# A change to a kernel

A Trainium2 kernel in Tile. Each change is traced through the code before it is run; then its result is given, and at the end why.

## The inputs

From the reference program:

~~~python
D_MODEL = 1024
BATCH = 1
SEQ = 512
DEPTH = 2
N_MIXERS = 2
EPS = 1e-6
LRU_WIDTH = 1280
LRU_BLOCKS = 10
LRU_BLOCK_W = LRU_WIDTH // LRU_BLOCKS
LRU_CONV = 4
LRU_C = 8.0
N_HEADS = 16
HEAD_DIM = 64
N_KV = 4
GROUP = N_HEADS // N_KV
N_BRANCH = 3
CMP_BLOCK = 32
CMP_STRIDE = 16
CMP_HIDDEN = 256
SEL_BLOCK = 64
N_SELECT = 8
WINDOW = 512
Q_BLOCK = 64
FORCED_BONUS = 1e4
NEG = -1e30
Q_COLS = N_HEADS * HEAD_DIM
KV_COLS = 2 * N_KV * HEAD_DIM
NSA_IN = Q_COLS + N_BRANCH * KV_COLS + N_BRANCH * N_HEADS
D_FF = 3072
FFN_CONV = 3
kernel_name = "hybrid_rglru_nsa_convffn"
_drawn_inputs = setup_inputs
def setup_inputs(seed: int = 0) -> dict:
    key = jax.random.key(seed)
    ks = iter(jax.random.split(key, 32))
    n_a = len(range(0, DEPTH, N_MIXERS))
    n_b = len(range(1, DEPTH, N_MIXERS))
    def nrm(shape, scale):
        return jax.random.normal(next(ks), shape, jnp.float32) * scale
    def gain(shape):
        return 1.0 + nrm(shape, 0.05)
    x = nrm((BATCH, SEQ, D_MODEL), 1.0)
    lru_norm_g = gain((n_a, D_MODEL))
    lru_w_in = nrm((n_a, D_MODEL, 2 * LRU_WIDTH), D_MODEL ** -0.5)
    lru_conv_w = nrm((n_a, LRU_CONV, LRU_WIDTH), LRU_CONV ** -0.5)
    lru_conv_b = nrm((n_a, LRU_WIDTH), 0.02)
    lru_gate_w = nrm((n_a, 2, LRU_BLOCKS, LRU_BLOCK_W, LRU_BLOCK_W), LRU_BLOCK_W ** -0.5)
    lru_gate_b = nrm((n_a, 2, LRU_WIDTH), 0.1)
    a_c = jax.random.uniform(next(ks), (n_a, LRU_WIDTH), jnp.float32, 0.9, 0.999)
    s = a_c ** (1.0 / LRU_C)
    lru_a_param = jnp.log(s) - jnp.log1p(-s)
    lru_w_out = nrm((n_a, LRU_WIDTH, D_MODEL), LRU_WIDTH ** -0.5)
    nsa_norm_g = gain((n_b, D_MODEL))
    nsa_w_in = nrm((n_b, D_MODEL, NSA_IN), D_MODEL ** -0.5)
    nsa_cmp_pos = nrm((n_b, 2, CMP_BLOCK, HEAD_DIM), 0.1)
    nsa_cmp_w1 = nrm((n_b, 2, CMP_BLOCK * HEAD_DIM, CMP_HIDDEN), (CMP_BLOCK * HEAD_DIM) ** -0.5)
    nsa_cmp_b1 = nrm((n_b, 2, CMP_HIDDEN), 0.02)
    nsa_cmp_w2 = nrm((n_b, 2, CMP_HIDDEN, HEAD_DIM), CMP_HIDDEN ** -0.5)
    nsa_w_out = nrm((n_b, Q_COLS, D_MODEL), Q_COLS ** -0.5)
    ffn_norm_g = gain((DEPTH, D_MODEL))
    ffn_w_in = nrm((DEPTH, D_MODEL, 2 * D_FF), D_MODEL ** -0.5)
    ffn_conv_w = nrm((DEPTH, FFN_CONV, D_FF), FFN_CONV ** -0.5)
    ffn_conv_b = nrm((DEPTH, D_FF), 0.02)
    ffn_w_out = nrm((DEPTH, D_FF, D_MODEL), D_FF ** -0.5)
    final_norm_g = gain((D_MODEL,))
    return {"x": x, "lru_norm_g": lru_norm_g, "lru_w_in": lru_w_in, "lru_conv_w": lru_conv_w,
            "lru_conv_b": lru_conv_b, "lru_gate_w": lru_gate_w, "lru_gate_b": lru_gate_b,
            "lru_a_param": lru_a_param, "lru_w_out": lru_w_out, "nsa_norm_g": nsa_norm_g,
            "nsa_w_in": nsa_w_in, "nsa_cmp_pos": nsa_cmp_pos, "nsa_cmp_w1": nsa_cmp_w1,
            "nsa_cmp_b1": nsa_cmp_b1, "nsa_cmp_w2": nsa_cmp_w2, "nsa_w_out": nsa_w_out,
            "ffn_norm_g": ffn_norm_g, "ffn_w_in": ffn_w_in, "ffn_conv_w": ffn_conv_w,
            "ffn_conv_b": ffn_conv_b, "ffn_w_out": ffn_w_out, "final_norm_g": final_norm_g}
def setup_inputs(seed=0):
    import zlib
    import numpy as np
    out = dict(_drawn_inputs(seed))
    spreads = {}
    factors = {'lru_gate_b': 3.014, 'nsa_norm_g': 2.73, 'nsa_cmp_b1': 8.0, 'ffn_conv_b': 3.863}
    for name, (base, spread) in spreads.items():
        noise = np.random.default_rng([zlib.crc32(name.encode()), seed]).standard_normal(out[name].shape)
        drawn = base * np.exp(spread * noise) if base else spread * noise
        out[name] = __import__('jax').numpy.asarray(drawn.astype(out[name].dtype))
    for name, factor in factors.items():
        out[name] = (out[name] * factor).astype(out[name].dtype)
    return out
~~~

## The kernel

This version passes the check below. Parts that the changes do not touch are left out, as marked.

~~~python
from contextlib import ExitStack
import numpy as np
import concourse.bass as bass
import concourse.bacc as bacc
import concourse.tile as tile
from concourse import mybir
from concourse.bass_utils import run_bass_kernel_spmd
F32 = mybir.dt.float32
F32R = mybir.dt.float32r
AF = mybir.ActivationFunctionType
ALU = mybir.AluOpType
AX = mybir.AxisListType
NEG = -1e30
NT = 512
KD = 8
NB = 10
NF = 24
DMA = 3
SSQ = (1, 1, 1, 1)
GB = 2
# ... lines 21 to 30 left out
LAT_V = (0.8, 1.6, 2.5)
# ... lines 32 to 35 left out
EVAC = 0.72
# ... lines 37 to 62 left out
P_FW, P_FB = 120, 264
P_B1, P_POS = 312, 316
P_END = 380
C_ID, C_D, C_DC, C_SC, C_ROW, C_ONE, C_SL = 0, 128, 640, 768, 776, 777, 778
C_END = 794
def constants():
    c = np.zeros((128, C_END), np.float32)
    p = np.arange(128)[:, None]
    c[:, C_ID:C_ID + 128] = np.eye(128)
    d = np.arange(512)[None] - 384 - p
    c[:, C_D:C_D + 512] = np.where(d <= 0, d, NEG)
    for i in range(4):
        t = 128 * i + p
        j = np.arange(32)[None]
        dd = np.where((16 * j + 31 <= t) & (j < 31), 16 * j + 15.5 - t, NEG)
# ... lines 78 to 81 left out
    c[:, C_ROW] = np.arange(128) >= 31
    c[:, C_ONE] = 1.0
    c[:, C_SL:C_SL + 16] = SLOPE
    return c
class Trunk:
    def __init__(self, ctx, tc, a, stages):
        self.ctx, self.tc, self.a, self.stages = ctx, tc, a, stages
        self.nc = tc.nc
        nc = self.nc
        self.T, self.V, self.S, self.G = nc.tensor, nc.vector, nc.scalar, nc.gpsimd
        ep = lambda **k: ctx.enter_context(tc.tile_pool(**k))
        self.cp = ep(name="cp", bufs=1)
        self.wp = ep(name="wp", bufs=2)
        self.np_ = ep(name="np", bufs=2)
        self.pp = ep(name="pp", bufs=1, space=bass.MemoryType.PSUM)
    def ring(self, *banks):
        banks = list(banks)
        def new():
            banks.append(banks.pop(0))
            return self.pp.tile([128, NT], F32, name=f"bank{banks[-1]}")
# ... lines 102 to 108 stand in the diff
                w.append((a["lru_in"][NB + n], 1024, True))
# ... lines 110 to 130 stand in the diff
            return self.wx.tile([128, 1024], dt, name=name + "x")
        return self.wp.tile([128, 1024], dt, name=name)
    def _dma(self, i):
        src, n, sp = self.ws[i]
        raw = self.wtile(i, F32, "wraw")
        self.wraw[i] = raw
        if i > 0:
            self.nc.sync.dma_start(raw[:, :n], src)
    def _split(self, i):
        src, n, sp = self.ws[i]
        raw = self.wraw.pop(i)
        hi = self.wtile(i, F32R, "whi")
        lo = self.wtile(i, F32R, "wlo")
        for c in ([slice(0, n // 2), slice(n // 2, n)] if i == 0 else [slice(0, n)]):
            self.S.activation(hi[:, c], raw[:, c], AF.Copy)
            (self.G.tensor_sub if self.manual and WLO else self.V.tensor_sub)(lo[:, c], raw[:, c], hi[:, c].bitcast(F32))
        self.wt[i] = (hi, lo)
    def w(self):
        i = self.wi
        self.wi += 1
        if self.manual:
            return self.wt.pop(i)
        while self.wd < min(i + DMA, len(self.ws)):
            self._dma(self.wd)
            self.wd += 1
        while self.wsp < min(i + 1 + self.spl, len(self.ws)):
            with self.tc.high_priority(offset=HP):
                self._split(self.wsp)
            self.wsp += 1
        return self.wt.pop(i)
    def ahead(self):
        if self.wsp < len(self.ws):
            self._split(self.wsp)
            self.wsp += 1
            if self.wd < min(self.wsp + 1, len(self.ws)):
                self._dma(self.wd)
                self.wd += 1
    def mm3(self, ps, wh, wl, xh, xl, first, last):
        mm = self.T.matmul
        mm(ps, wh, xh, start=first, stop=False)
        mm(ps, wh, xl, start=False, stop=False)
        mm(ps, wl, xh, start=False, stop=last)
    def proj(self, ps, w, xs, ks, nk=KD, M=128, off=0):
        hi, lo = w
        for j, k in enumerate(ks):
            xh, xl = xs[k]
            sl = slice(j * M, (j + 1) * M)
            self.mm3(ps, hi[:, sl], lo[:, sl], xh, xl, k == 0, k == nk - 1)
    def tact(self, out, in_, func, **k):
        ins = self.S.activation(out, in_, func, **k)
        ins = getattr(ins, "ins", ins)
        grp = {AF.Tanh: AF.Sigmoid}.get(func, func)
        if grp == self.tgrp:
            deps = [] if self.manual else self.tins[:1]
        else:
            deps, self.tins, self.tgrp = self.tins, [], grp
        for d in deps:
            self.tc.add_manual_dep(ins, d, mybir.DependencyInfo(
                mybir.DependencyClass.NoSync, mybir.DependencyReason.DATA), reason="table order")
        self.tins.append(ins.name)
    def norm_begin(self, gcol):
        self.gcol = gcol
        self.ssum = self.np_.tile([128, NT], F32, name="ssum", bufs=1)
        self.xs = [None] * KD
# ... lines 195 to 198 left out
    def norm_split(self, k):
        x = self.x[k]
        g = self.prm[:, self.gcol + k:self.gcol + k + 1]
        xh = self.cp.tile([128, NT], F32R, name=f"xh{k}")
        xl = self.cp.tile([128, NT], F32R, name=f"xl{k}")
        self.S.activation(xh, x, AF.Copy, scale=g)
        self.V.scalar_tensor_tensor(xl, x, g, xh.bitcast(F32), op0=ALU.mult, op1=ALU.subtract)
        self.xs[k] = (xh, xl)
    def norm_sq(self, k, first):
# ... lines 208 to 210 left out
        else:
            sq = self.np_.tile([128, NT], F32, name="sq")
            self.S.activation(sq, x, AF.Square)
            self.sq_eng.tensor_add(self.ssum, self.ssum, sq)
    def norm_finish(self, newps):
        T, V = self.T, self.V
        ps = newps()
        parts = [self.ssum] + ([self.ssum2] if self.ssum2 is not None else [])
        self.ssum2 = None
        for t in range(4):
            for j, s in enumerate(parts):
                T.matmul(ps[:, t:t + 1], s[:, 128 * t:128 * t + 128], self.cst[:, C_ONE:C_ONE + 1],
                         start=(j == 0), stop=(j == len(parts) - 1))
        v = self.np_.tile([128, 4], F32, name="nv", bufs=1)
        V.tensor_scalar(v, ps[:, :4], 1.0 / 1024.0, 1e-6, op0=ALU.mult, op1=ALU.add)
        self.rtok = self.np_.tile([128, 4], F32, name="rtok", bufs=1)
        self.G.tensor_tensor(self.rtok, v, self.mhalf, op=ALU.pow)
    def norm_spread(self, newps):
        T = self.T
        ps = newps()
        for t in range(4):
            T.matmul(ps[:, 128 * t:128 * t + 128], self.rtok[:, t:t + 1].to_broadcast([128, 128]),
                     self.ident, start=True, stop=True)
        self.rbc = self.np_.tile([128, NT], F32, name="rbc", bufs=1)
        self.S.activation(self.rbc, ps, AF.Copy)
    def start(self):
        nc, a = self.nc, self.a
        self.prm = self.cp.tile([128, P_END], F32, name="prm")
# ... lines 239 to 241 left out
        self.tins, self.tgrp, self.manual = [], None, False
# ... lines 243 to 247 left out
        src, n, _ = self.ws[0]
# ... lines 249 to 251 left out
        for k in range(KD):
            nc.sync.dma_start(self.x[k], a["x"][k])
            if k == 1:
                nc.sync.dma_start(self.wraw[0][:, h1], src[:, h1])
            if k == 4:
                self._dma(1)
                self.wd = 2
        nc.scalar.dma_start(self.cst, a["cst"])
        nc.scalar.dma_start(self.prm[:, P_CW:], a["prm"][:, P_CW:])
        self.ident = self.cst[:, C_ID:C_ID + 128]
    def warm_up(self, n):
        z = self.np_.tile([128, NT], F32R, name="ssum", bufs=1)
        self.V.memset(z.bitcast(F32), 0.0)
        ps = self.ring(7)()
        for _ in range(n):
            self.T.matmul(ps, z[:, :128], z, start=True, stop=True)
    def run(self):
        wx = ExitStack()
        extra = lambda: wx.enter_context(self.tc.tile_pool(name="wx", bufs=1))
        self.wx = extra()
        self.warm_up(WARM)
        self.start()
        st = self.stages
        g0 = {"lru": P_LRUG, "ffn0": P_FFNG, "nsa": P_NSAG, "ffn1": P_FFNG + 8}
        seq = [s for s in ("lru", "ffn0", "nsa", "ffn1") if s in st]
        self.norm_begin(g0[seq[0]])
        self.sq_eng = self.V
        self.ssum2 = self.np_.tile([128, NT], F32, name="rbc", bufs=1)
        for k in range(KD):
            self.norm_split(k)
            if k < KG:
                sq = self.ssum2 if k == 0 else self.np_.tile([128, NT], F32, name="sq")
                self.G.tensor_mul(sq, self.x[k], self.x[k])
                if k > 0:
                    self.G.tensor_add(self.ssum2, self.ssum2, sq)
            else:
                self.norm_sq(k, k == KG)
            if k in (0, 4):
                self._split(self.wsp)
# ... lines 291 to 312 stand in the diff
            if m == 0:
                self.norm_begin(self.next_g)
            self.norm_add(m, self.next_split)
    def final(self, ts, newps, sq=None):
        T, V, prm = self.T, self.V, self.prm
        n = (ts.stop - ts.start) // 128
        parts = [self.ssum[:, ts]] + ([sq] if sq is not None else [])
        ps = newps()
        for t in range(n):
            for j, p in enumerate(parts):
                T.matmul(ps[:, t:t + 1], p[:, 128 * t:128 * t + 128], self.cst[:, C_ONE:C_ONE + 1],
                         start=(j == 0), stop=(j == len(parts) - 1))
        v = self.np_.tile([128, 4], F32, name="fv")
        V.tensor_scalar(v[:, :n], ps[:, :n], 1.0 / 1024.0, 1e-6, op0=ALU.mult, op1=ALU.add)
        rt = self.np_.tile([128, 4], F32, name="frt")
        self.G.tensor_tensor(rt[:, :n], v[:, :n], self.mhalf[:, :n], op=ALU.pow)
        yield
        ps = newps()
        for t in range(n):
            T.matmul(ps[:, 128 * t:128 * t + 128], rt[:, t:t + 1].to_broadcast([128, 128]),
                     self.ident, start=True, stop=True)
        for k in range(KD):
            x = self.x[k][:, ts]
            if "raw" not in self.stages:
                V.scalar_tensor_tensor(x, x, prm[:, P_FING + k:P_FING + k + 1], ps[:, :128 * n],
                                       op0=ALU.mult, op1=ALU.mult)
            (self.nc.scalar if k % 2 else self.nc.sync).dma_start(self.a["out"][k][:, ts], x)
    def lru(self):
        S, V, G, T, prm = self.S, self.V, self.G, self.T, self.prm
        with ExitStack() as s:
            hp = s.enter_context(self.tc.tile_pool(name="lru_h", bufs=1))
            p = s.enter_context(self.tc.tile_pool(name="lru_t", bufs=2))
            newacc, newg = self.ring(*range(6)), self.ring(6, 7)
            col = lambda c: prm[:, c:c + 1]
            py, px, pg = {}, {}, {}
            y, xc, xcs, r, ig, u, sq = {}, {}, {}, {}, {}, {}, {}
            hy = {}
            def project(d, n):
                d[n] = newacc()
# ... lines 352 to 355 left out
            def conv(n):
                xr = p.tile([128, NT], F32, name="xr")
                V.tensor_mul(xr, px[n], self.rbc)
                xc[n] = p.tile([128, NT], F32, name="xc", bufs=3)
                S.activation(xc[n], xr, AF.Identity, scale=col(P_CW + 30 + n), bias=col(P_CB + n))
                for k in (2, 1, 0):
                    d = 3 - k
                    V.scalar_tensor_tensor(xc[n][:, d:], xr[:, :NT - d], col(P_CW + 10 * k + n),
                                           xc[n][:, d:], op0=ALU.mult, op1=ALU.add)
                ch = p.tile([128, NT], F32R, name="ch")
                cl = p.tile([128, NT], F32R, name="cl")
                S.activation(ch, xc[n], AF.Copy)
                V.tensor_sub(cl, xc[n], ch.bitcast(F32))
                xcs[n] = (ch, cl)
            gw = {}
            def gate_w(n):
                raw = p.tile([128, 256], F32, name="graw", bufs=GB)
                self.nc.sync.dma_start(raw, self.a["lru_gate"][n])
                hi = p.tile([128, 256], F32R, name="ghi", bufs=GB)
                lo = p.tile([128, 256], F32R, name="glo", bufs=GB)
# ... lines 376 to 378 left out
            def gate_mm(n):
                hi, lo = gw.pop(n)
# ... lines 381 to 383 left out
                for j in range(2):
                    ps = newg()
                    sl = slice(128 * j, 128 * j + 128)
# ... lines 387 to 399 left out
            def sqrts(ns):
                for n in ns:
                    sq[n] = p.tile([128, NT], F32, name="sqr", bufs=5)
# ... lines 403 to 414 left out
            def back3(n):
                hh = hp.tile([128, NT], F32R, name=f"hh{n}")
                hl = hp.tile([128, NT], F32R, name=f"hl{n}")
# ... lines 418 to 421 left out
            late = []
            def at(d, *fs):
                while len(late) <= d:
                    late.append([])
                late[d] += fs
# ... lines 427 to 438 left out
            last = {g[-1]: g for g in groups}
# ... lines 440 to 460 left out
            def outp(ps, w, ks, off=0):
                hi, lo = w
                for j, k in enumerate(ks):
                    sl = slice(off + j * 128, off + j * 128 + 128)
# ... lines 465 to 467 left out
            if NB - 2 in last:
                burst(last[NB - 2])
            while late:
# ... lines 471 to 473 left out
            burst(last[NB - 1])
            while late:
                tick()
            po = {}
            for h, ms in enumerate((range(DEF), range(DEF, KD))):
                for m in ms:
                    po[m] = newacc()
                    outp(po[m], self.w(), range(KA))
                w = self.w()
                for j in range(4):
                    m = 4 * h + j
                    outp(po[m], w, range(KA, NB), 128 * (NB - KA) * j)
                    self.resid(m, po[m])
    def softplus(self, hp):
        V, S = self.V, self.S
        t = lambda nm: hp.tile([128, NB], F32, name="sp_" + nm)
        z, nz, mx, ab, ex = t("z"), t("nz"), t("mx"), t("ab"), t("ex")
        V.tensor_scalar(z, self.prm[:, P_AP:P_AP + NB], -1.0, None, op0=ALU.mult)
        V.tensor_scalar(mx, z, 0.0, None, op0=ALU.max)
        V.scalar_tensor_tensor(ab, z, -1.0, z, op0=ALU.mult, op1=ALU.max)
        self.tact(ex, ab, AF.Exp, scale=-1.0)
        d, q, q2, po = t("d"), t("q"), t("q2"), t("po")
        V.tensor_scalar(d, ex, 2.0, None, op0=ALU.add)
        V.reciprocal(d, d)
        V.tensor_mul(q, ex, d)
        V.tensor_mul(q2, q, q)
        V.tensor_scalar(po, q2, 2.0 / 17.0, 2.0 / 15.0, op0=ALU.mult, op1=ALU.add)
        for k in (13, 11, 9, 7, 5, 3, 1):
            V.tensor_mul(po, po, q2)
            V.tensor_scalar(po, po, 2.0 / k, None, op0=ALU.add)
        V.tensor_mul(po, po, q)
        V.tensor_add(po, po, mx)
        sp = hp.tile([128, 2, NB], F32, name="sp")
# ... lines 507 to 567 stand in the diff
        a = self.a
        i = lambda m: (a["nsa_in"][m], 1024, True)
        w = [i(m) for m in (8, 9, 10, 11)]
        w += [(a["nsa_v"][c], 1024, True) for c in range(4)]
        w += [(a["nsa_g"], 384, True)]
        w += [i(m) for m in (12, 14, 0, 1)]
        w += [i(x if k == 'q' else 13 + 2 * x[0]) for k, x, *_ in FILL if k in 'qk']
        w += [(a["nsa_out"][h, m], 1024, True) for h in range(2) for m in range(KD // 2)]
        return w
    def nsa(self):
        S, V, G, T, prm, cst = self.S, self.V, self.G, self.T, self.prm, self.cst
        tc, a = self.tc, self.a
        with ExitStack() as s:
            kp = s.enter_context(tc.tile_pool(name="nsa_k", bufs=1))
            qp = s.enter_context(tc.tile_pool(name="nsa_q", bufs=4))
            K2h = [kp.tile([128, 2, NT], F32R, name=f"K2h{g}") for g in range(4)]
            K2l = [kp.tile([128, 2, NT], F32R, name=f"K2l{g}") for g in range(4)]
            V2 = kp.tile([128, 4, 2, 4, 128], F32R, name="V2")
# ... lines 586 to 589 left out
            def project():
                ps = newacc()
                self.proj(ps, self.w(), self.xs, range(KD))
                return ps
            def q_parts(m, ps, e="V"):
                st = {}
                sub = V.tensor_sub if e == "V" else self.G.tensor_sub
                def qn():
                    st["qn"] = qp.tile([128, NT], F32, name="qn", bufs=1)
                    V.scalar_tensor_tensor(st["qn"], ps(), cst[:, C_SC + m:C_SC + m + 1], self.rbc,
                                           op0=ALU.mult, op1=ALU.mult)
                def ahi():
                    qa = Q[2 * m] = qp.tile([128, NT], F32R, name="qa")
                    S.activation(qa[:64], st["qn"][:64], AF.Copy)
                def bhi():
                    qb = Q[2 * m + 1] = qp.tile([128, NT], F32R, name="qb")
                    S.activation(qb[64:], st["qn"][64:], AF.Copy)
# ... lines 607 to 613 left out
            def k_parts(br, j, ps, e="V"):
                st = {}
                sub = V.tensor_sub if e == "V" else self.G.tensor_sub
# ... lines 617 to 619 left out
                def hi(gg, o):
                    S.activation(K2h[2 * j + gg][64 * o:64 * o + 64, br], st["kn"][64 * gg:64 * gg + 64], AF.Copy)
                def lo(gg, o):
# ... lines 623 to 639 left out
            cp = cs.enter_context(tc.tile_pool(name="nsa_c", bufs=1))
            newT, newS, newO, afill = (self.ring(*b) for b in ((4, 5, 6), (2, 3), (0, 1), (7,)))
            newacc = self.ring(4, 5, 6, 7)
            Gt = [cp.tile([128, 16, 4, 31], F32, name=f"G{kv}") for kv in range(2)]
            first = [project()]
# ... lines 645 to 647 left out
            for kv in range(2):
                for j in range(2):
                    ps = first[j] if kv == 0 else project()
                    t0 = cp.tile([128, NT], F32, name="t0", bufs=2)
                    V.tensor_mul(t0, ps, self.rbc)
                    tv = t0.rearrange("p (c l) -> p l c", l=16)
                    for gg in range(2):
                        b = 64 * gg
                        for par in range(2):
                            ob = 64 * par
                            for hf in range(2):
                                src = tv[b:b + 64, par::2, hf:hf + 31]
                                pc = P_POS + 32 * kv + 16 * par + 8 * hf
                                pos = prm[b:b + 64, pc:pc + 8].unsqueeze(2).to_broadcast([64, 8, 31])
                                eng = V if hf == 0 else G
# ... lines 663 to 665 left out
            def load_w1(n):
                w1.append(cp.tile([128, 1024], F32, name="w1", bufs=4))
# ... lines 668 to 673 left out
            for c in range(4):
                hi, lo = self.w()
                for kk in range(2):
                    k = 2 * c + kk
                    xh, xl = self.xs[k]
                    sl = slice(512 * kk, 512 * kk + 512)
                    for t in range(4):
                        ts = slice(128 * t, 128 * t + 128)
# ... lines 682 to 746 left out
            ap_ = s.enter_context(tc.tile_pool(name="nsa_a", bufs=2))
            newP = lambda dt: ap_.tile([128, NT], dt, name="P", bufs=NP)
            oT = {}
            todo = []
            def at(step, eng, f):
                todo.append((step, "SVGT".index(eng), len(todo), f))
            def perform():
                for step, eng, n, f in sorted(todo):
                    f()
                todo.clear()
# ... lines 757 to 775 left out
                    st["X"] = ap_.tile([128, NT], F32, name="X", bufs=1)
                    dt = cst[:, C_DC:C_DC + 128].rearrange("p (i c) -> p i c", c=32)
                    V.tensor_add(v4(st["X"]), v4(st["pc"]), dt.unsqueeze(2).to_broadcast([128, 4, 4, 32]))
# ... lines 779 to 782 left out
                    V.tensor_sub(v3(st["X"]), v3(st["X"]), st["mx"].unsqueeze(2).to_broadcast([128, 16, 32]))
# ... lines 784 to 786 left out
                        self.G.tensor_mul(v4(st["X"])[:, i], v4(st["X"])[:, i], sl)
# ... lines 788 to 794 left out
                    self.G.tensor_mul(v3(st["X"]), v3(st["X"]), sm.to_broadcast([128, 16, 32]))
# ... lines 796 to 853 left out
                            V.tensor_tensor_reduce(pt[:, sl], st["sp", b][:, sl],
                                                   cst[:, C_D + 384 - 128 * i:C_D + 512], -SLOPE[4 * g + r],
                                                   3e38, ALU.add, ALU.min, accum_out=st["nm"][:, br, r:r + 1])
# ... lines 857 to 931 left out
                    (V if OLO == "V" else G).tensor_sub(ol[:, :, qs], st["o"], oh[:, :, qs].bitcast(F32))
# ... lines 933 to 936 left out
            def proj_in(kind, x):
                def run(t0, t1):
                    st = {}
                    steps = [t0 + GAP + (t1 - t0 - 2 * GAP) * k / (KD - 1) for k in range(KD)]
                    def ch(k):
                        if k == 0:
                            st["ps"], st["w"] = afill(), self.w()
                        if k == 2:
                            self.ahead()
                        hi, lo = st["w"]
                        sl = slice(128 * k, 128 * k + 128)
                        self.mm3(st["ps"], hi[:, sl], lo[:, sl], *self.xs[k], k == 0, k == KD - 1)
                    for k in range(KD):
                        at(steps[k], "T", lambda k=k: ch(k))
                    s1 = steps[-1] + EVAC
                    if kind == "q":
                        parts = q_parts(x, lambda: st["ps"], QLO)
                    else:
                        parts = k_parts(*x, lambda: st["ps"], KLO)
                    for d, e, f in parts:
                        at(s1 + d, e, f)
                return run
            wout = {}
            def proj_out(hf, m, newps):
                def run(t0, t1):
                    st = {}
                    steps = [t0 + GAP + (t1 - t0 - 2 * GAP) * k / 3 for k in range(4)]
                    def ch(j):
                        if j == 0:
                            st["ps"] = newps()
                            if m % 2 == 0:
                                wout[hf] = self.w()
                        if j == 1 and self.manual and m % 2 == 0:
                            self.ahead()
                        hi, lo = wout[hf]
                        sl = slice(512 * (m % 2) + 128 * j, 512 * (m % 2) + 128 * j + 128)
                        oh, ol = oT[2 * hf + j // 2]
                        self.mm3(st["ps"], hi[:, sl], lo[:, sl], oh[:, j % 2], ol[:, j % 2], j == 0, j == 3)
                    for j in range(4):
                        at(steps[j], "T", lambda j=j: ch(j))
                    at(steps[-1] + EVAC, "V", lambda: self.resid(m, st["ps"], last=(hf == 1)))
# ... lines 978 to 984 left out
            for (g, i, brs, w, n), (s0, sn) in zip(win, slots):
# ... lines 986 to 989 left out
                ts = [w + n * j / len(kts) for j in range(len(kts))]
# ... lines 991 to 993 left out
            for kind, x, t0, t1 in FILL:
                if kind == "c":
                    compressed(x, t0, gs[x] + CMP)
                elif kind == "o":
                    proj_out(0, x, afill)(t0, t1)
                else:
                    proj_in(kind, x)(t0, t1)
            compressed(0, CMP0, gs[0] + CMP)
            with tc.manual_schedule():
                self.manual = True
                perform()
            self.manual = False
            for m in range(KD):
                proj_out(1, m, newT)(0, 4)
                perform()
def body(tc, a, stages=("lru", "ffn0", "nsa", "ffn1")):
    with ExitStack() as ctx:
        Trunk(ctx, tc, a, stages).run()
def pack(inputs):
    f = {k: np.asarray(v) for k, v in inputs.items()}
    kt = lambda w, m: w.reshape(-1, 128, m, 128).transpose(2, 1, 0, 3)
    c = np.ascontiguousarray
    col = lambda v: v.reshape(-1, 128).T
    d = {}
    d["x"] = c(f["x"][0].T.reshape(8, 128, 512))
    prm = [col(f["lru_norm_g"][0]), col(f["nsa_norm_g"][0]), col(f["ffn_norm_g"][0]),
           col(f["ffn_norm_g"][1]), col(f["final_norm_g"])]
    prm += [col(f["lru_conv_w"][0, k]) for k in range(4)]
    prm += [col(f["lru_conv_b"][0])]
    prm += [col(f["lru_gate_b"][0, j]) for j in range(2)]
    prm += [col(f["lru_a_param"][0])]
    prm += [col(f["ffn_conv_w"][l, k]) for l in range(2) for k in range(3)]
    prm += [col(f["ffn_conv_b"][l]) for l in range(2)]
    prm += [col(f["nsa_cmp_b1"][0, j]) for j in range(2)]
    for kv in range(2):
        for par in range(2):
            q = f["nsa_cmp_pos"][0, kv, par::2].T
            prm.append(np.concatenate([q, q], 0))
    d["prm"] = c(np.concatenate(prm, 1))
    d["cst"] = constants()
    d["lru_in"] = c(kt(f["lru_w_in"][0], 20)).reshape(20, 128, 1024)
    d["lru_gate"] = c(f["lru_gate_w"][0].transpose(1, 2, 0, 3)).reshape(10, 128, 256)
# ... lines 1036 to 1044 stand in the diff
    d["nsa_in"] = c(kt(np.concatenate(wq, 1), 16)).reshape(16, 128, 1024)
    wv = np.concatenate([w[:, 1792:2048], w[:, 2304:2560]], 1)
    d["nsa_v"] = c(wv.reshape(4, 2, 128, 512).transpose(0, 2, 1, 3)).reshape(4, 128, 1024)
    d["nsa_g"] = c(w[:, 2560:].reshape(8, 128, 48).transpose(1, 0, 2)).reshape(128, 384)
    w1 = f["nsa_cmp_w1"][0].reshape(2, 4, 4, 128, 256)
    d["cmp_w1"] = c(w1.transpose(0, 1, 3, 2, 4)).reshape(2, 4, 128, 1024)
    w2 = f["nsa_cmp_w2"][0].reshape(2, 2, 128, 64)
    w2 = np.concatenate([w2, w2], 3)
    d["cmp_w2"] = c(w2.transpose(2, 0, 1, 3)).reshape(128, 512)
    wo = f["nsa_w_out"][0].reshape(2, 4, 128, 8, 128)
    wo = wo.transpose(0, 3, 2, 1, 4).reshape(2, 4, 2, 128, 512)
    d["nsa_out"] = c(wo.transpose(0, 1, 3, 2, 4)).reshape(2, 4, 128, 1024)
    return d
def kernel(**inputs):
    nc = bacc.Bacc("TRN2", target_bir_lowering=False, num_devices=1)
    arrays, a = {}, {}
    for name, v in pack(inputs).items():
# ... lines 1062 to 1069 left out
    return np.ascontiguousarray(o.reshape(1024, 512).T)[None]
~~~

## The check

Each version is built for the chip and then run in the instruction-level simulator with its race detector on. The run must end, and the outputs must be finite and agree with the reference within bounds. A version can fail by a data race, a semaphore race, a deadlock, NaN or inf, wrong values, a read of memory that it has not written, or a refusal by the build. The simulator fills memory that was never written with NaN and refuses most reads of bytes that still belong to an earlier tile. Tile gives a tile its slot at its first write; tiles of one tag take their slots in the order in which the code first writes them, while other ready work may be reordered; a deadlock over slots is found when the kernel is built.

## Change 1, to the kernel above

~~~diff
--- before.py
+++ after.py
@@ -102,7 +102,6 @@
         return new
     def plan(self):
         a, w = self.a, []
-        nsa = (0, 0)
         if "lru" in self.stages:
             for n in range(NB):
                 w.append((a["lru_in"][n], 1024, True))
@@ -110,21 +109,16 @@
             oa = [(a["lru_oa"][m], 128 * KA, True) for m in range(KD)]
             ob = [(a["lru_ob"][h], 512 * (NB - KA), True) for h in range(2)]
             w += oa[:DEF] + ob[:1] + oa[DEF:] + ob[1:]
+        nx = len(w)
         for l in range(2):
             if l == 1 and "nsa" in self.stages:
-                n0 = len(w)
                 w += self.nsa_plan()
-                nsa = (n0, len(w) + DMA)
             if f"ffn{l}" in self.stages:
-                for f in range(NF):
-                    w.append((a["ffn_in"][l, f], 1024, True))
-                    w.append((a["ffn_in"][l, NF + f], 1024, True))
-                for m in range(KD):
-                    for c in range(3):
-                        w.append((a["ffn_out"][l, m, c], 1024, True))
+                for q in range(NF):
+                    w.append((a["ffn_out"][l, q], 1024, True))
         self.ws, self.wi, self.wd, self.wsp = w, 0, 0, 0
         self.wraw, self.wt = {}, {}
-        self.wx_in = lambda i: not nsa[0] <= i < nsa[1]
+        self.wx_in = lambda i: i < nx
         self.spl = 2
     def wtile(self, i, dt, name):
         if i % 3 == RX and self.wx_in(i):
@@ -291,22 +285,20 @@
                 self.wsp += 1
         for s, nx in zip(seq, seq[1:] + [None]):
             self.next_g = g0[nx] if nx else P_FING
-            self.next_split = nx is not None
+            self.next_split = nx is not None and nx[:3] != "ffn"
+            self.last = nx is None
             self.sq_eng = self.G if SSQ[seq.index(s)] else self.V
             if s == "lru":
                 self.lru()
-            elif s == "nsa":
                 wx.close()
                 self.spl = 1
+            elif s == "nsa":
                 self.nsa()
-                self.wx = extra()
-                self.spl = 2
             else:
                 self.ffn(int(s[-1]))
-        if self.next_split or seq[-1][:3] != "ffn":
+        if seq[-1][:3] != "ffn":
             for _ in self.final(slice(0, NT), self.ring(0, 1)):
                 pass
-        wx.close()
     def resid(self, m, ps, last=True):
         self.V.tensor_add(self.x[m], ps, self.x[m])
         if last:
@@ -507,61 +499,272 @@
         V.tensor_scalar(sp[:, 0], po, 4.0, None, op0=ALU.mult)
         V.tensor_scalar(sp[:, 1], po, -8.0, None, op0=ALU.mult)
         return sp
+    def ffn_x(self, j, sp, hp):
+        S, V = self.S, self.V
+        g = lambda k: self.prm[:, self.gcol + k:self.gcol + k + 1]
+        raw = sp.tile([128, 2048], F32, name="sg")
+        r3 = raw.rearrange("p (s c) -> p s c", c=256)
+        blk = lambda i: raw[:, 256 * i:256 * i + 256]
+        xv = lambda k: self.x[k].rearrange("p (s c) -> p s c", c=256)
+        S.activation(r3[:, 0:8:7], xv(2 * j), AF.Copy, scale=g(2 * j))
+        S.activation(r3[:, 3:6:2], xv(2 * j + 1), AF.Copy, scale=g(2 * j + 1))
+        b11, d1, d2, b21, t3, b22, t4, b12 = (blk(i) for i in range(8))
+        V.tensor_sub(d1, b11, b12)
+        V.scalar_tensor_tensor(d2, b22, -1.0, d1, op0=ALU.mult, op1=ALU.subtract)
+        V.tensor_sub(t3, b22, b12)
+        V.scalar_tensor_tensor(t4, d2, -1.0, b21, op0=ALU.mult, op1=ALU.subtract)
+        his, los = [], []
+        for n, (c0, c1) in enumerate(((0, 512), (512, 1024), (1024, 1792))):
+            if n < 2:
+                hi = self.cp.tile([128, NT], F32R, name=f"xh{2 * j + n}")
+                lo = self.cp.tile([128, NT], F32R, name=f"xl{2 * j + n}")
+            else:
+                hi = hp.tile([128, 768], F32R, name=f"xth{j}")
+                lo = hp.tile([128, 768], F32R, name=f"xtl{j}")
+            S.activation(hi, raw[:, c0:c1], AF.Copy)
+            V.tensor_sub(lo, raw[:, c0:c1], hi.bitcast(F32))
+            for c in range(0, c1 - c0, 256):
+                his.append(hi[:, c:c + 256])
+                los.append(lo[:, c:c + 256])
+        return his, los
     def ffn(self, l):
-        S, V, prm = self.S, self.V, self.prm
+        S, V, G, T, prm, tc = self.S, self.V, self.G, self.T, self.prm, self.tc
         col = lambda c: prm[:, c:c + 1]
         with ExitStack() as s:
-            hp = s.enter_context(self.tc.tile_pool(name=f"ffn_h{l}", bufs=1))
-            p = s.enter_context(self.tc.tile_pool(name=f"ffn_t{l}", bufs=2))
-            newacc = self.ring(*range(8))
-            h = []
+            pool = lambda n, b: s.enter_context(tc.tile_pool(name=f"{n}{l}", bufs=b, reuse_waits="tile"))
+            hp = pool("ffn_h", 1)
+            p = pool("ffn_t", 2)
+            ep = pool("ffn_e", 1)
+            xp = pool("ffn_x", 1)
+            ip = pool("ffn_w", 2)
+            sp = pool("ffn_s", 1)
+            newR, newW, newO = self.ring(0, 1), self.ring(2, 3), self.ring(4, 5, 6, 7)
+            raws, sums, wts = {}, {}, {}
+            def w_dma(f):
+                raws[f] = ip.tile([128, 2048], F32, name="wa")
+                self.nc.sync.dma_start(raws[f], self.a["ffn_in"][l, f])
+                wts[f] = {}
+            A11, A12, A22, A21 = (slice(512 * i, 512 * i + 512) for i in range(4))
+            def w_sum(f, n):
+                w = raws[f]
+                if n == 0:
+                    sums[f] = sp.tile([128, 2048], F32, name="sg")
+                t = sums[f]
+                s1, s2, s3, s4 = (t[:, 512 * i:512 * i + 512] for i in range(4))
+                if n == 0:
+                    G.tensor_add(s1, w[:, A21], w[:, A22])
+                elif n == 1:
+                    V.tensor_add(s2, s1, w[:, A11])
+                elif n == 2:
+                    G.tensor_add(s3, w[:, A11], w[:, A21])
+                else:
+                    V.tensor_add(s4, s2, w[:, A12])
+            SPLIT = {"a": (0, 0, 1024), "s": (1, 0, 1024), "t": (1, 1024, 2048), "d": (0, 1024, 1536)}
+            def w_src(f, k):
+                src, c0, c1 = SPLIT[k]
+                return (sums if src else raws)[f][:, c0:c1], c1 - c0
+            def w_hi(f, k):
+                src, n = w_src(f, k)
+                hi = (ep if k == "d" else sp).tile([128, n], F32R, name="wh" + k)
+                S.activation(hi, src, AF.Copy)
+                wts[f][k] = [hi]
+            def w_lo(f, k):
+                src, n = w_src(f, k)
+                lo = (ep if k == "d" else sp).tile([128, n], F32R, name="wl" + k)
+                V.tensor_sub(lo, src, wts[f][k][0].bitcast(F32))
+                wts[f][k].append(lo)
+            def o_split(e, end):
+                i = self.wsp
+                if i >= min(end, len(self.ws)):
+                    return
+                if e == "S":
+                    hi = self.wtile(i, F32R, "whi")
+                    S.activation(hi, self.wraw[i], AF.Copy)
+                    self.wt[i] = (hi,)
+                else:
+                    lo = self.wtile(i, F32R, "wlo")
+                    hi = self.wt[i][0]
+                    V.tensor_sub(lo, self.wraw.pop(i), hi.bitcast(F32))
+                    self.wt[i] = (hi, lo)
+                    self.wsp += 1
+                    o_load()
+            def o_load():
+                while self.wd < min(self.wsp + 2, len(self.ws)):
+                    self._dma(self.wd)
+                    self.wd += 1
+            w_dma(0)
+            for n in range(4):
+                w_sum(0, n)
+            for k in "astd":
+                w_hi(0, k)
+                w_lo(0, k)
+            w_dma(1)
+            X = [self.ffn_x(j, sp, ep if j == 3 else xp) for j in range(KD // 2)]
+            todo = []
+            def at(step, eng, f):
+                todo.append((step, "VSGTP".index(eng), len(todo), f))
+            def perform():
+                for step, eng, n, f in sorted(todo):
+                    f()
+                todo.clear()
+            h = {}
+            PROD = {"P1": ("a", 0, 0), "Q5": ("s", 0, 1), "Q6": ("s", 512, 2), "P2": ("a", 512, 3),
+                    "P7": ("t", 0, 4), "P3": ("t", 512, 5), "Q4": ("d", 0, 6)}
+            def product(f, name, out, first, js=range(4)):
+                k, c, b = PROD[name]
+                wh, wl = wts[f][k]
+                for j in js:
+                    sl = slice(c + 128 * j, c + 128 * j + 128)
+                    xh, xl = X[j][0][b], X[j][1][b]
+                    mm = lambda w, x, st: T.matmul(out, w, x, start=st, stop=True, skip_group_check=True)
+                    mm(wh[:, sl], xh, first and j == 0)
+                    mm(wh[:, sl], xl, False)
+                    mm(wl[:, sl], xh, False)
+            def in_step(f, t0):
+                st = {}
+                lo, hi = slice(0, 256), slice(256, 512)
+                R = lambda: st["R"][:, lo]
+                W = lambda c: st["W"][:, c]
+                def pe(t, name, where, first=False, js=range(4)):
+                    def run():
+                        if name == "P1" and 0 in js:
+                            st["R"] = newR()
+                        if name == "Q5" and 0 in js:
+                            st["W"] = newW()
+                        product(f, name, R() if where == "R" else W(where), first, js)
+                    at(t0 + t, "T", run)
+                if f == 0:
+                    pe(-.3, "P1", "R", True, range(3))
+                    pe(-.2, "Q5", hi, True, range(3))
+                    pe(-.1, "P2", lo, False, range(3))
+                    pe(0, "P1", "R", False, range(3, 4))
+                    pe(1.37, "Q5", hi, False, range(3, 4))
+                else:
+                    pe(0, "P1", "R", True)
+                    pe(1.37, "Q5", hi, True)
+                pe(2.74, "Q6", "R")
+                pe(4.1, "P2", lo, False, range(3, 4) if f == 0 else range(4))
+                pe(O1, "P7", "R")
+                pe(O1 + 1.37, "P3", hi)
+                pe(O1 + 2.74, "Q4", "R")
+                def first():
+                    st["a"] = p.tile([128, NT], F32, name="a")
+                    S.activation(st["a"][:, lo], R(), AF.Copy)
+                def q5():
+                    st["c"] = p.tile([128, 256], F32, name="c")
+                    S.activation(st["c"], W(hi), AF.Copy)
+                at(t0 + 1.5, "S", first)
+                at(t0 + 2.9, "S", q5)
+                at(t0 + 4.3, "S", lambda: S.activation(st["a"][:, hi], R(), AF.Copy))
+                e = t0 + O1 + 1.5
+                at(e, "V", lambda: V.tensor_add(st["c"], R(), st["c"]))
+                e += 1.4
+                at(e, "V", lambda: V.tensor_add(st["a"], st["W"], st["a"]))
+                at(e + .75, "V", lambda: V.tensor_mul(st["a"], st["a"], self.rbc))
+                c = P_FW + 72 * l + f
+                def tap():
+                    st["t"] = p.tile([128, NT], F32, name="t")
+                    S.activation(st["t"], st["a"], AF.Identity, scale=col(c + 48), bias=col(P_FB + 24 * l + f))
+                def conv(k):
+                    d = 2 - k
+                    V.scalar_tensor_tensor(st["t"][:, d:], st["a"][:, :NT - d], col(c + 24 * k),
+                                           st["t"][:, d:], op0=ALU.mult, op1=ALU.add)
+                at(e + 1.6, "S", tap)
+                at(e + 2.5, "V", lambda: conv(1))
+                at(e + 3.3, "V", lambda: conv(0))
+                at(e + 4.2, "S", lambda: self.tact(st["t"], st["t"], AF.Gelu_apprx_tanh))
+                at(e + 5.0, "G", lambda: G.tensor_mul(st["t"], st["t"], self.rbc))
+                def out1(half):
+                    ts = lo if half == 0 else hi
+                    V.scalar_tensor_tensor(st["a"][:, ts], R() if half == 0 else st["c"], -1.0, st["t"][:, ts],
+                                           op0=ALU.mult, op1=ALU.mult)
+                at(e + 6.8, "V", lambda: out1(0))
+                at(e + 7.2, "V", lambda: out1(1))
+                def hhi():
+                    hh = hp.tile([128, NT], F32R, name=f"fh{f % 8}")
+                    S.activation(hh, st["a"], AF.Copy)
+                    h[f] = [hh]
+                def hlo():
+                    hl = hp.tile([128, NT], F32R, name=f"fl{f % 8}")
+                    V.tensor_sub(hl, st["a"], h[f][0].bitcast(F32))
+                    h[f].append(hl)
+                at(e + 7.7, "S", hhi)
+                at(e + 8.5, "V", hlo)
+                n = f + 1
+                if n < NF:
+                    if n + 1 < NF:
+                        at(t0 + 1.6, "P", lambda: w_dma(n + 1))
+                    at(t0 - 2.6, "G", lambda: w_sum(n, 0))
+                    at(t0 - .9, "V", lambda: w_sum(n, 1))
+                    at(t0 - .8, "G", lambda: w_sum(n, 2))
+                    at(t0 + 1.0, "V", lambda: w_sum(n, 3))
+                    for k, t in (("s", 4.6), ("a", 5.9), ("t", O1 + 2.9), ("d", O1 + 4.3)):
+                        at(t0 + t, "S", lambda k=k: w_hi(n, k))
+                        at(t0 + t + 1.1, "V", lambda k=k: w_lo(n, k))
+            o, ow = {}, {}
+            def o_mm(g, m, fs, ts=slice(0, NT)):
+                hi, lo = ow[m // 2]
+                for i in fs:
+                    sl = slice(512 * (m % 2) + 128 * i, 512 * (m % 2) + 128 * i + 128)
+                    hh, hl = h[4 * g + i]
+                    self.mm3(o[m][:, :ts.stop - ts.start], hi[:, sl], lo[:, sl], hh[:, ts], hl[:, ts],
+                             i == 0, i == 3)
+            def o_step(g, m, t):
+                def run():
+                    if m % 2 == 0:
+                        ow[m // 2] = self.wt.pop(self.wi)
+                        self.wi += 1
+                    o[m] = newO()
+                    o_mm(g, m, range(4))
+                at(t, "T", run)
+                at(t + 2.95, "V", lambda: self.resid(m, o[m], last=False))
+            wb, t0 = self.wi, 0.
             for f in range(NF):
-                pa = newacc()
-                self.proj(pa, self.w(), self.xs, range(KD))
-                if f == 0:
-                    self.norm_finish(newacc)
-                pb = newacc()
-                self.proj(pb, self.w(), self.xs, range(KD))
-                if f == 0:
-                    self.norm_spread(newacc)
-                ar = p.tile([128, NT], F32, name="ar")
-                V.tensor_mul(ar, pa, self.rbc)
-                t = p.tile([128, NT], F32, name="t")
-                c = P_FW + 72 * l + f
-                S.activation(t, ar, AF.Identity, scale=col(c + 48), bias=col(P_FB + 24 * l + f))
-                for k in (1, 0):
-                    d = 2 - k
-                    V.scalar_tensor_tensor(t[:, d:], ar[:, :NT - d], col(c + 24 * k), t[:, d:],
-                                           op0=ALU.mult, op1=ALU.add)
-                self.tact(t, t, AF.Gelu_apprx_tanh)
-                b = p.tile([128, NT], F32, name="b")
-                V.tensor_mul(b, pb, self.rbc)
-                V.tensor_mul(b, b, t)
-                hh = hp.tile([128, NT], F32R, name=f"fh{f}")
-                hl = hp.tile([128, NT], F32R, name=f"fl{f}")
-                S.activation(hh, b, AF.Copy)
-                V.tensor_sub(hl, b, hh.bitcast(F32))
-                h.append((hh, hl))
-            for m in range(KD if self.next_split else KD - 1):
-                ps = newacc()
-                for c in range(3):
-                    self.proj(ps, self.w(), h, range(8 * c, 8 * c + 8), nk=NF)
-                self.resid(m, ps)
-            if not self.next_split:
+                g = f // 4 - 1
+                late = f % 4 == 0
+                O1 = 5.5 + (2.75 if g >= 0 and not late else 0)
+                in_step(f, t0)
+                if g >= 0:
+                    for e in range(2):
+                        o_step(g, 2 * (f % 4) + e, t0 + (5.5 if e == 0 and not late else O1 + 4.1 + 2.75 * (e if late else 0)))
+                    at(t0 + 5.6, "S", lambda f=f: o_split("S", wb + f - 2))
+                    at(t0 + 6.8, "V", lambda f=f: o_split("V", wb + f - 2))
+                t0 += 9.6 + (5.5 if g >= 0 else 0)
+            at(4.0, "P", o_load)
+            at(3.0, "T", lambda: self.norm_finish(newO))
+            at(7.0, "T", lambda: self.norm_spread(newO))
+            with tc.manual_schedule():
+                self.manual = True
+                perform()
+            self.manual = False
+            g = NF // 4 - 1
+            for m in range(4):
+                if m % 2 == 0:
+                    ow[m // 2] = self.w()
+                o[m] = newO()
+                o_mm(g, m, range(3))
+            for m in range(KD - self.last):
+                if m < 4:
+                    o_mm(g, m, range(3, 4))
+                else:
+                    if m % 2 == 0:
+                        ow[m // 2] = self.w()
+                    o[m] = newO()
+                    o_mm(g, m, range(4))
+                self.resid(m, o[m])
+            if self.last:
                 m = KD - 1
-                ws = [self.w() for c in range(3)]
                 fin = iter(())
                 for hf in range(2):
                     ts = slice(256 * hf, 256 * hf + 256)
-                    hs = [(a[:, ts], b[:, ts]) for a, b in h]
-                    ps = newacc()
-                    for c in range(3):
-                        self.proj(ps[:, :256], ws[c], hs, range(8 * c, 8 * c + 8), nk=NF)
-                        next(fin, None)
-                    V.tensor_add(self.x[m][:, ts], ps[:, :256], self.x[m][:, ts])
+                    o[m] = newO()
+                    o_mm(g, m, range(2), ts)
+                    next(fin, None)
+                    o_mm(g, m, range(2, 4), ts)
+                    V.tensor_add(self.x[m][:, ts], o[m][:, :256], self.x[m][:, ts])
                     sq = self.np_.tile([128, NT], F32, name="sq")
                     S.activation(sq[:, :256], self.x[m][:, ts], AF.Square)
-                    fin = self.final(ts, newacc, sq[:, :256])
+                    fin = self.final(ts, newO, sq[:, :256])
                 for _ in fin:
                     pass
     def nsa_plan(self):
@@ -1036,9 +1239,11 @@
     wo = kt(f["lru_w_out"][0], 8).reshape(8, 128, 1280)
     d["lru_oa"], d["lru_ob"] = c(wo[:, :, :128 * KA]), c(
         wo[:, :, 128 * KA:].reshape(2, 4, 128, -1).transpose(0, 2, 1, 3).reshape(2, 128, -1))
-    d["ffn_in"] = c(np.stack([kt(f["ffn_w_in"][l], 48) for l in range(2)])).reshape(2, 48, 128, 1024)
-    d["ffn_out"] = c(np.stack([kt(f["ffn_w_out"][l], 8).reshape(8, 128, 3, 1024).transpose(0, 2, 1, 3)
-                               for l in range(2)]))
+    fi = f["ffn_w_in"].reshape(2, 4, 2, 128, 2, NF, 128).transpose(0, 5, 3, 4, 2, 1, 6)
+    d["ffn_in"] = c(np.stack([fi[:, :, :, 0, 0], fi[:, :, :, 0, 1], fi[:, :, :, 1, 1], fi[:, :, :, 1, 0]],
+                             3)).reshape(2, NF, 128, 2048)
+    fo = f["ffn_w_out"].reshape(2, 6, 4, 128, 4, 2, 128).transpose(0, 1, 4, 3, 5, 2, 6)
+    d["ffn_out"] = c(fo).reshape(2, NF, 128, 1024)
     w = f["nsa_w_in"][0]
     kv = 1024 + 512 * np.arange(3)
     wq = [w[:, :1024], w[:, 1024:1536], w[:, 1536:1792], w[:, 2048:2304]]
~~~

### Trace

1. The hunks in order.
- `plan`: `ffn_in` leaves the stream `ws`. `ffn_out` stays at 24 entries per layer, now indexed `[l, q]`, and `wx_in` is `i < nx`.
- `run`: `wx` closes after `lru`, and `next_split` is off before an FFN.
- `ffn_x`: new. It uses tag `sg` in pool `sp`, plus `xh*`, `xl*`, `xth*`, `xtl*`.
- `ffn`: rewritten. Its pools have `reuse_waits="tile"`, `ffn_w` has 2 buffers and `ffn_s` has 1. Rings are R (0,1), W (2,3) and O (4..7). Order is fixed by `manual_schedule`.
- `pack`: new layouts of `ffn_in` and `ffn_out`.

2. Is the algebra right?
- `ffn_x` gives d1 = b11-b12, d2 = -(b22-b12+b11), t3 = b22-b12 and t4 = -d2-b21. Indices 0..6 are b11, d1, d2, b21, t3, b22, t4.
- `w_sum` gives s1 = A21+A22, s2 = s1+A11, s3 = A11+A21 and s4 = s2+A12.
- These are Winograd's sums with the first row of A negated. The results are C11 = P1+P2, C12 = P1+Q6+Q5+P3, -C21 = P1+Q6+P7+Q4 and -C22 = P1+Q6+P7+Q5.
- The code keeps P1 and P1+Q6 in `a` and Q5 in `c`. It adds `st["W"]` to `a`, and adds R after P7 to `c`. The factor -1.0 in `out1` restores the sign. The algebra closes.

3. Does `pack` agree with the slices `A11, A12, A22, A21`? After the transpose the axes are (l, f, p, branch, parity, j, c). The stack takes (0,0), (0,1), (1,1), (1,0), each 4*128 = 512 columns, which matches `sl = c + 128*j`. `ffn_out` is (l, g, m//2, p, m%2, i, c), which matches `512 * (m % 2) + 128 * i`. Both agree.

4. PSUM flags. Q5 is the first matmul in a W bank and carries the start flag. P2 then writes the other 256 columns without it. The Trainium skill says a start clears the bits of the whole bank in the quadrants it writes, and a later matmul overwrites where bits are clear. P2 at 4.1, or -0.2 for f = 0, follows Q5 at 1.37, or -0.3. P3 adds onto Q5 afterwards. R(f+2) opens at t0+19.2 on the short steps, after `out1(0)` of f at 5.5+1.5+1.4+6.8 = 15.2. No lost sums here.

5. Output groups and the weight stream.
- f = 3 has `hlo` at its t0 + 5.5+2.9+8.5 = 16.9. The first `o_step` of f = 4 is `late`, at O1+4.1 = 9.6 past t0, so 19.2 past f = 3's t0. `h[3]` exists by then.
- After `lru`, `wsp` is about wb+2. `o_split` at f = 4 has `end` = wb+2 and returns. At f = 5 it takes wb+2, whose raw `o_load` at 4.0 has fetched, and the two `whi` slots are free in order. No missing key.

6. Raw weights `wa`, two buffers. `w_dma(n + 1)` in step f loads raws[f+2] over raws[f]. The last read of raws[f] is `w_lo(f, "d")`, at O1+4.3+1.1 = 10.9 past the t0 of f-1. The load is at 9.6+1.6 = 11.2 past it. On the long steps it is 13.65 against 16.7. The order holds.

7. Split tiles, one buffer each. `whs` is rewritten at 4.6 after Q6 at 2.74, and `wha` at 5.9 after P2 at 4.1. `wht` comes at O1+2.9 after P3 at O1+1.37, and `whd` at O1+4.3 after Q4 at O1+2.74. All writes stand behind their readers.

8. Summed weights. `sums[f] = sp.tile([128, 2048], F32, name="sg")` sits in `sp = pool("ffn_s", 1)`, so sums[1] and sums[2] share one slot. Does sums[2] start after sums[1] is finished?
- Step f = 0 has g = -1, hence O1 = 5.5 and t0 = 0. It reads sums[1] as "s" at 4.6 and 5.7. It reads it as "t" by `w_hi(1, "t")` on S at 5.5+2.9 = 8.4 and by `w_lo(1, "t")` on V at 9.5.
- Step f = 1 has t0 = 9.6. It issues `w_sum(2, 0)` on G at 9.6-2.6 = 7.0, which is the first write of sums[2].
- The first write is thus placed before both "t" reads. It must wait until sums[1] is released, which depends on all its accessors, the V subtraction at 9.5 included.

9. A later instruction on another engine can still release the slot, so is there a cycle?
- `w_sum(2, 1)` is `V.tensor_add(s2, s1, w[:, A11])` at 9.6-0.9 = 8.7 on V. It reads the s1 that G's `w_sum(2, 0)` writes.
- `perform` sorts by step and the schedule is manual, so on V this add stands before `w_lo(1, "t")` at 9.5.
- V's add at 8.7 needs G's add. G's add needs the slot of sums[1]. That slot needs V's subtraction at 9.5, which stands behind the add at 8.7 on the same queue.
- The circle is closed. No engine speed opens it, since V's queue is strict FIFO, as the Trainium skill states.

10. Other trips.
- f = 1..3 also step by 9.6, so the start of the next sums at t0+7.0 again precedes the "t" reads at t0+8.4 and t0+9.5.
- A middle step such as f = 5 has O1 = 8.25 and step 15.1. The last "t" read is at 12.25 and the next first write at 12.5, so that phase is in order. A late step, f = 8, has 9.5 against 12.5.
- The last trip, f = 23, issues no `w_sum`. Only the short opening steps collide.

11. Could `reuse_waits="tile"` loosen this? Its meaning is not printed. If waits were only by bytes, s1 at 7.0 would follow the "s" reads and the circle would vanish. The printed rule gives a slot at the first write, after the earlier tile's release, and the name speaks of the tile. The uncertainty remains but is the smaller part.

12. Prologue. The `sg` tiles of `ffn_x` come after the splits of sums[0], and sums[1] at -2.6 comes after the fourth `ffn_x`. Those are in order. The first circle is therefore the one at sums[2].

13. Weighing. Algebra, layout, PSUM starts, `wa`, `wh*` and `fh*` close. The single `sg` slot in the first four steps yields a circular wait between V and G on every schedule that keeps the manual order. The forecast is a slot deadlock found when the kernel is built, before any value can be compared.

Verdict before the run: it deadlocks (chance of passing: 17 in 100).

### Result

The version deadlocked.

~~~text
DeadlockException: Deadlock detected!
Tile wa_1976 (needed by I-1977, InstDMACopy from kernel.py::545) is waiting for a slot of tag 'wa' (without tag= or offset=, a tile's tag is its name) of pool 'ffn_w0' (bufs=2); all of that tag's slots are held by wa_1723, wa_1845.
Tile sg_1911 (needed by I-1912, InstTensorTensor from kernel.py::555) is waiting for a slot of tag 'sg' (without tag= or offset=, a tile's tag is its name) of pool 'ffn_s0' (bufs=1); all of that tag's slots are held by sg_1803.
If the tiles on a line above must be live at the same time, raise bufs= for their tag or give some of them another tag.
  line 1271, in kernel: with tile.TileContext(nc) as tc:
~~~

## Trying a fix

Steps 8 and 9 found this. `sg_1911` is sums[2], waiting at I-1912 for `sg_1803`, sums[1]. The circle leaves `w_lo(1, "d")` unreached on V, so `wa_1723`, raws[1], blocks `wa_1976`, raws[3]. `w_sum` must start after the "t" reads; a second 8 KiB buffer looks too large.

~~~diff
--- before.py
+++ after.py
@@ -695,8 +695,8 @@
                     if n + 1 < NF:
                         at(t0 + 1.6, "P", lambda: w_dma(n + 1))
-                    at(t0 - 2.6, "G", lambda: w_sum(n, 0))
-                    at(t0 - .9, "V", lambda: w_sum(n, 1))
-                    at(t0 - .8, "G", lambda: w_sum(n, 2))
-                    at(t0 + 1.0, "V", lambda: w_sum(n, 3))
+                    at(t0, "G", lambda: w_sum(n, 0))
+                    at(t0 + 1.7, "V", lambda: w_sum(n, 1))
+                    at(t0 + 1.8, "G", lambda: w_sum(n, 2))
+                    at(t0 + 3.6, "V", lambda: w_sum(n, 3))
                     for k, t in (("s", 4.6), ("a", 5.9), ("t", O1 + 2.9), ("d", O1 + 4.3)):
                         at(t0 + t, "S", lambda k=k: w_hi(n, k))
~~~

Sums[2] now starts at 9.6, behind the V read at 9.5, so its slot wait points backwards on every queue. Sums s1 and s2 end at 1.7, before the split at 4.6; s4 at 3.6 precedes the "t" split at 8.4. Longer steps keep wider margins. No tile is added. The remaining risks are a space total close to the limit and a fault in a later part that the deadlock hid; both look smaller than the cure. Chance of passing: 82 in 100.

The patched version produced NaN or inf.

~~~text
output 0 (1, 512, 1024): relative error nan (under 2e-2 is asked for); farthest at (0, 0, 0): nan for 0.12100096791982651; 262144 of 524288 elements are not finite
~~~

### A second try, on top of the first

The run shows that the first fault is gone: the version now builds and ends, and one that the deadlock hid shows. The message counts 262144 non-finite elements, which is 256 tokens times 1024 channels, with one at token 0. `final` is a generator with one `yield`, so a first `next` computes `rt` and a second scales x and issues the DMAs to `out`. The old loop called `next(fin, None)` three times in the second half, the rewritten one once. Then `fin = self.final(ts, newO, sq[:, :256])` replaces the suspended generator of tokens 0 to 255, whose output is never written. The closing `for _ in fin` drains only the second half's. A repair has to resume the first generator before the replacement. The other caller, in `run`, exhausts its generator and needs nothing.

~~~diff
--- before.py
+++ after.py
@@ -762,4 +762,5 @@
                     next(fin, None)
                     o_mm(g, m, range(2, 4), ts)
+                    next(fin, None)
                     V.tensor_add(self.x[m][:, ts], o[m][:, :256], self.x[m][:, ts])
                     sq = self.np_.tile([128, NT], F32, name="sq")
~~~

In the second half the added call resumes the first generator past its `yield`, so tokens 0 to 255 are scaled and stored; in the first half `iter(())` gives nothing. The call takes one more bank of the four in `newO`, while `o[m]` and the `rt` sums keep theirs, so the ring does not wrap onto a live bank. The count fits exactly. What remains is a value error that the NaN masks, which the traced algebra makes unlikely. Chance of passing: 92 in 100.

The patched version passed the check.

The run confirms both repairs together: the build finds no deadlock and all tokens are written with values in bounds. On a chip the patched version was not run. The patch cures both faults. It gives up the early start of `w_sum`, on the longer steps too, where `t0 - 2.6` already followed the last "t" read. That a second 8 KiB buffer "looks too large" rests partly on left-out lines, and no run tested it.

## Why change 1 failed

For the deadlock the deciding rule is Tile's, as the check states it: tiles of one tag take their slots in the order in which the code first writes them, so with one buffer a new tile waits for the old one's last reader. Before the change `ffn` had no weight sums and no manual order.

For the NaN it is Python's: a suspended generator runs only when resumed. The output it left unwritten reads as NaN in the simulator. The old loop called `next(fin, None)` three times in the second half, and the second call finished the first half's generator.

On a chip. The build stops while the instructions are being ordered, so no program exists and nothing reaches a chip.

The trace in hindsight. The forecast of a slot deadlock was right, and steps 8 and 9 decided it. The trace missed the second fault: no step followed `final` and its `yield` through the rewritten last half, and the weighing in step 13 leaves it out. The deadlock hid it until the first try had run.

One detail of step 4 is false: it puts Q5 at -0.3 and P2 at -0.2 for f = 0, but the code has `pe(-.2, "Q5", ...)` and `pe(-.1, "P2", ...)`, with P1 at -0.3. P2 still follows Q5, so its conclusion stands.

Step 6 clears the order of `wa`, and the message's `wa` line agrees with that as a consequence of the circle. Step 11 left open what `reuse_waits="tile"` does; the result settles that it does not open this slot by bytes.

To carry over. When a hand-ordered schedule reuses a one-buffer tile, compare the new tile's first write with the old tile's last read for every step length, and check whether that last read stands in its queue behind an instruction that waits, directly or through other engines, for the new tile. When a loop that advances a generator is rewritten, count the resumptions against its yields before the generator is replaced.
